# A change to a kernel

A Trainium2 kernel in raw Bass. Each change is traced through the code before it is run; then its result is given, and at the end why.

## The inputs

From the reference program:

~~~python
D_MODEL = 1024
BATCH = 1
SEQ = 256
DEPTH = 2
D_MIX = D_MODEL
RET_HEADS = 4
RET_HEAD_DIM = 128
RET_WIDTH = RET_HEADS * RET_HEAD_DIM
RET_CHUNK = 128
GDN_HEADS = 4
GDN_HEAD_DIM = 128
GDN_WIDTH = GDN_HEADS * GDN_HEAD_DIM
GDN_CHUNK = 64
CONV_K = 5
D_FF = 2816
MEM_LEN = 256
XATTN_HEADS = 4
XATTN_HEAD_DIM = D_MODEL // XATTN_HEADS
ROPE_BASE = 10000.0
NORM_EPS = 1e-6
N_SUBLAYERS = 4
IN_COLS = 4 * RET_WIDTH + 4 * GDN_WIDTH + 4 * GDN_HEADS
IN_SPLITS = (RET_WIDTH, 2 * RET_WIDTH, 3 * RET_WIDTH, 4 * RET_WIDTH,
             4 * RET_WIDTH + 3 * GDN_WIDTH, 4 * RET_WIDTH + 4 * GDN_WIDTH,
             4 * RET_WIDTH + 4 * GDN_WIDTH + 2 * GDN_HEADS)
DEPTH_2 = 1
SSM_EXPAND = 2
SSM_D_INNER = SSM_EXPAND * D_MODEL
SSM_HEAD_DIM = 64
SSM_N_HEADS = SSM_D_INNER // SSM_HEAD_DIM
SSM_N_GROUPS = 4
SSM_D_STATE = 128
SSM_CONV = 4
SSM_CHUNK = 128
SSM_CONV_DIM = SSM_D_INNER + 2 * SSM_N_GROUPS * SSM_D_STATE
ATT_HEAD_DIM = 128
ATT_HEADS_PER_GROUP = 4
def setup_inputs(seed=0):
    out = dict(first_inputs(seed))
    for name, value in second_inputs(seed + 1).items():
        if name != "x":
            out[name + "_2"] = value
    return out
def setup_inputs(seed=0):
    import zlib
    import numpy as np
    out = dict(_drawn_inputs(seed))
    spreads = {}
    factors = {'gdn_norm': 3.676,
     'norm_mix_2': 3.123,
     'b_gate_2': 22.393,
     'conv_b_2': 8.0,
     'd_skip_2': 30.528,
     'ssm_norm_2': 5.119,
     'norm_ffn_2': 3.335}
    for name, (base, spread) in spreads.items():
        noise = np.random.default_rng([zlib.crc32(name.encode()), seed]).standard_normal(out[name].shape)
        drawn = base * np.exp(spread * noise) if base else spread * noise
        out[name] = __import__('jax').numpy.asarray(drawn.astype(out[name].dtype))
    for name, factor in factors.items():
        out[name] = (out[name] * factor).astype(out[name].dtype)
    return out
~~~

## The kernel

This version passes the check below. Parts that the changes do not touch are left out, as marked.

~~~python
from contextlib import ExitStack
import numpy as np
import concourse.bass as bass
from concourse import mybir
F32 = mybir.dt.float32
F32R = mybir.dt.float32r
I32 = mybir.dt.int32
AF = mybir.ActivationFunctionType
ALU = mybir.AluOpType
AX = mybir.AxisListType.X
P = 128
SEQ = 256
# ... lines 13 to 30 left out
TWO_PI = 2.0 * np.pi
BASE, LEVELS = 16, 3
FIRST_LEVEL, LAST_LEVEL = 4, 6
C_IDENT, C_ONES, C_UI, C_LI = 0, 128, 256, 384
# ... lines 35 to 41 stand in the diff
    c[:, C_IDENT:C_IDENT + P] = np.eye(P)
    c[:, C_ONES:C_ONES + P] = 1.0
    c[:, C_UI:C_UI + P] = i[None, :] >= i[:, None]
    c[:, C_LI:C_LI + P] = i[None, :] <= i[:, None]
    n = np.arange(SEQ)
    for t in range(NT):
        c[:, C_REL + t * SEQ:C_REL + (t + 1) * SEQ] = n[None, :] - (i[:, None] + t * P)
    inv = (10000.0 ** (-np.arange(0, P, 2, dtype=np.float32) / np.float32(P))).astype(np.float32)
    c[:, C_INV] = np.concatenate([inv, inv])
    c[:, C_INV + 1] = np.where(i < 64, -1.0, 1.0)
    direction, half = (i % 32) // 4 % 2, i % 2
    for d in range(2):
        for h in range(2):
# ... lines 55 to 60 stand in the diff
    m = np.zeros((P, LEVELS, 2, P), np.float32)
    for l in range(LEVELS):
        s = BASE << l
        same = (i[:, None] // (2 * s) == i[None, :] // (2 * s)) & (i[:, None] // s != i[None, :] // s)
# ... lines 65 to 67 left out
def attention_masks():
    m = np.zeros((P, 3, NT, SEQ), np.float32)
    k = np.arange(SEQ)
    for g, (window, dil) in enumerate(((128, 1), (512, 4), (2048, 16))):
        for t in range(NT):
            dist = (np.arange(P) + t * P)[:, None] - k[None, :]
            ok = (dist >= 0) & (dist % dil == 0) & (dist <= window)
            m[:, g, t] = np.where(ok, 0.0, -1e30)
    return m.reshape(P, 3 * NT * SEQ)
def rope_tables():
    half = np.arange(64, dtype=np.float32)
    inv = (np.float32(10000.0) ** (-half / np.float32(64))).astype(np.float32)
    ang = (np.arange(SEQ, dtype=np.float32)[None, :] * inv[:, None]).astype(np.float64)
    cos, sin = np.cos(ang), np.sin(ang)
    return np.concatenate([np.concatenate([cos, cos]), np.concatenate([-sin, sin])], axis=1).astype(np.float32)
# ... lines 83 to 85 left out
    def count(self, name, k=1):
        self.n[name] = self.n.get(name, 0) + k
        return self.n[name]
# ... lines 89 to 92 left out
def build(nc, a, out):
    ctx = ExitStack()
    with ctx:
        def sb(name, shape, dt=F32):
            return ctx.enter_context(nc.sbuf_tensor(name, shape, dt))
# ... lines 98 to 101 left out
        sems = Sems()
        whi = [sb(f"whi{i}", [P, UNIT], F32R) for i in range(RING)]
        land0 = nc.sbuf_base
        sb("landing", [P, LAND * UNIT])
        raw = [nc.alloc_sbuf_tensor_at(f"raw{i}", [P, UNIT], F32, offset=land0 + 4 * UNIT * i) for i in range(LAND)]
        wlo = [nc.alloc_sbuf_tensor_at(f"wlo{i}", [P, UNIT], F32R, offset=land0 + 4 * UNIT * i) for i in range(LAND)]
        x = sb("x", [P, NT, D])
        u_base = nc.sbuf_base
        sb("u_region", [P, 4096])
        uT = [nc.alloc_sbuf_tensor_at(("uT_hi", "uT_lo")[i], [P, KT, SEQ], F32R, offset=u_base + 8192 * i) for i in range(2)]
        inverse = [nc.alloc_sbuf_tensor_at(f"inverse{i}", [P, 16, P], F32, offset=u_base + 8192 * i) for i in range(2)]
        mT = [sb("memT_hi", [P, KT, SEQ], F32R), sb("memT_lo", [P, KT, SEQ], F32R)]
        h_base = nc.sbuf_base
        sb("h_region", [P, 2048])
        hT = [nc.alloc_sbuf_tensor_at(("hT_hi", "hT_lo")[i], [P, 4, SEQ], F32R, offset=h_base + 4096 * i) for i in range(2)]
        lowerT = nc.alloc_sbuf_tensor_at("lowerT", [P, 16, P], F32, offset=h_base)
        rows = sb("rows", [P, 3, D])
        cst = sb("cst", [P, C_LEN])
        lvl = sb("lvl", [P, 2 * LEVELS * P], mybir.dt.bfloat16)
        msk4 = sb("msk4", [P, 4, P], mybir.dt.bfloat16)
        small = sb("small", [P, 488])
        st = sb("st", [P, 64])
        A = 15616
        arena_base = nc.sbuf_base
        arena = sb("arena", [P, A])
        bank = [ctx.enter_context(nc.psum_tensor(f"bank{i}", [P, 512], F32)) for i in range(8)]
        ident = cst[:, C_IDENT:C_IDENT + P]
        ones = cst[:, C_ONES:C_ONES + P]
        UI = cst[:, C_UI:C_UI + P]
        LI = cst[:, C_LI:C_LI + P]
        def view(off, *dims):
            n = int(np.prod(dims))
# ... lines 134 to 141 left out
        h_last = [nc.alloc_sbuf_tensor_at(("h_last_hi", "h_last_lo")[i], [P, 2, SEQ], F32R, offset=arena_base + 4 * (3072 + 512 * i))
# ... lines 143 to 191 left out
        pxT = [view(7216 + 512 * i, 2, 256) for i in range(2)]
        S_LG, S_AL, S_DT, S_GN, S_CV, S_AB = 0, 8, 16, 24, 152, 212
        S_LEN = 340
# ... lines 195 to 200 stand in the diff
        xdt = view(5144, NT, 512)
        xdec = view(6168, 512)
        btok = view(6680, P)
# ... lines 204 to 208 left out
        gs = view(11264, 2, 192)
# ... lines 210 to 239 left out
        def _(sp):
# ... lines 241 to 243 left out
            sp.dma_start(cst[:, 0:P], a["cst"][:, 0:P]).then_inc(sems["ident_in"], 16)
# ... lines 245 to 247 left out
            sp.dma_start(cst[:, P:], a["cst"][:, P:]).then_inc(sems["cst_in"], 16)
            sp.dma_start(posi, a["pos"].to_broadcast((P, SEQ))).then_inc(sems["pos_in"], 16)
# ... lines 250 to 259 left out
        def _(pool):
            p = Prog(pool)
            def masks_of(l):
                for h in range(HEADS):
# ... lines 264 to 269 left out
                    pool.tensor_tensor(LM[h].rearrange("p (a b) d -> p a b d", a=2), LT[h].rearrange("p (a b) d -> p a b d", a=2),
                                       m[:, :, None, :].to_broadcast((P, 2, 2, P)), ALU.mult).then_inc(sems["level"], 1)
# ... lines 272 to 275 left out
            mix0 = [L * LAYER_UNITS + FFN_UNITS for L in range(DEPTH)]
            for n in range(N_UNITS):
                pool.wait_ge(sems["w_hi"], p.count("w_hi"))
                for c in range(0, UNIT, UNIT // 4):
                    k = slice(c, c + UNIT // 4)
                    r = pool.tensor_tensor(wlo[n % LAND][:, k], raw[n % LAND][:, k], whi[n % RING][:, k].bitcast(F32),
                                           ALU.subtract)
                r.then_inc(sems["w_lo"], 1)
                if n == 8:
                    pool.wait_ge(sems["cst_in"], 16)
                    for i, m in enumerate((UI, UI, LI, LI)):
# ... lines 287 to 300 left out
        def _(act):
            p = Prog(act)
            state = {"split": 0, "row": 0}
            def fn(o, i, f, **k):
                return act.activation(o, i, f, **k)
            def split(k=1):
                for _ in range(k):
# ... lines 308 to 314 left out
                    fn(whi[s][:], raw[b][:], AF.Copy).then_inc(sems["w_hi"], 1)
# ... lines 316 to 318 left out
            def row():
                r = state["row"]
                if r < N_ROWS:
                    act.dma_start(rows[:, r % 3, :], a["rows"][r:r + 1, :].to_broadcast((P, D)))\
# ... lines 323 to 359 left out
            def u_hi(t):
                for h in range(2):
                    b = 4 + 2 * t + h
                    act.wait_ge(sems[f"act_bank{b}"], p.count(f"act_bank{b}"))
                    fn(uT[0][:, 4 * h:4 * h + 4, t * P:(t + 1) * P], bank[b][:, :].rearrange("p (a b) -> p a b", a=4), AF.Copy)\
# ... lines 365 to 377 left out
            def hi_parts(dst, banks):
                for n, b in enumerate(banks):
                    act.wait_ge(sems[f"act_bank{b}"], p.count(f"act_bank{b}"))
                    fn(dst[0][:, 2 * n:2 * n + 2, :], bank[b][:, :].rearrange("p (a b) -> p a b", a=2), AF.Copy)\
                        .then_inc(sems["hi_part"], 1)
            def ffn(u0, memory=False, late=None):
                for c in range(CH):
# ... lines 385 to 403 left out
                    fn(h_slot(c, 0), bank[b[0]][:, :].rearrange("p (a b) -> p a b", a=2), AF.Copy).then_inc(sems["h_hi"], 1)
# ... lines 405 to 418 left out
            def rotary_tables():
# ... lines 420 to 425 left out
                fn(cosT[:, :], cosT[:, :], AF.Copy, scale=-2.0, bias=1.0).then_inc(sems["trig"], 1)
# ... lines 427 to 431 left out
            def memory_scaled(t, b0):
                act.wait_ge(sems["mem_recip"], p.count("mem_recip"))
                act.wait_ge(sems["h_lo"], L * 2 * CH + t + 2)
# ... lines 435 to 437 left out
            def memory_hi(t, b0):
                for h in range(2):
                    b = b0 + h
                    act.wait_ge(sems[f"act_bank{b}"], p.count(f"act_bank{b}"))
                    fn(mT[0][:, 4 * h:4 * h + 4, t * P:(t + 1) * P], bank[b][:, :].rearrange("p (a b) -> p a b", a=4), AF.Copy)\
                        .then_inc(sems["mem_hi"], 1)
            for L in range(DEPTH):
                base = L * LAYER_UNITS
                if L == 0:
# ... lines 447 to 458 left out
                if L == 0:
                    row()
                    act.dma_start(small[:, 0:S_LEN], a["small"][0]).then_inc(sems["small_in"], 16)
                ffn(base, True, None if L else rotary_tables)
# ... lines 463 to 466 left out
                def tok_out(j, b):
# ... lines 468 to 473 left out
                    if j < 2:
                        fn(rv[:, j, :], bank[b][:, :], AF.Copy).then_inc(sems["tok_out"], 1)
                    else:
# ... lines 477 to 482 stand in the diff
                for h in range(HEADS):
                    act.wait_ge(sems["ret_arg"], p.count("ret_arg"))
                    fn(dret[h], dret[h], AF.Exp).then_inc(sems["ret_decay"], 1)
# ... lines 486 to 519 left out
                def swap(j):
# ... lines 521 to 523 left out
                    if j >= 2:
                        act.wait_ge(sems["rotated"], p.count("rotated"))
                    fn(sw[j % 2][0:64], bv[64:128], AF.Copy)
                    fn(sw[j % 2][64:128], bv[0:64], AF.Copy).then_inc(sems["swapped"], 1)
                    split_to(u + 1)
                def decay(h):
                    act.wait_ge(sems["decay_arg"], p.count("decay_arg"))
# ... lines 531 to 536 stand in the diff
                fn(gat[:, :, 40:48], gat[:, :, 40:48], AF.Exp).then_inc(sems["col_decay"], 1)
                decay(0)
                decay(1)
                swap(2)
                swap(3)
                p.skip("rotated", 2)
# ... lines 543 to 548 left out
                def memory_out(n):
# ... lines 550 to 552 left out
                    fn(kx[:, 2 * n:2 * n + 2, :], bank[b][:, :].rearrange("p (a b) -> p a b", a=2), AF.Copy)\
                        .then_inc(sems[f"act_read{b}"], 1)
                    split_to(u + 1)
                def values_out(pr, t):
# ... lines 557 to 561 left out
                    fn(vx_pair[pr][:, :, t, :], bank[b][:, :].rearrange("p (a b) -> p a b", a=2), AF.Copy)\
# ... lines 563 to 565 left out
                for l in range(FIRST_LEVEL, LAST_LEVEL + 1):
                    for h in range(HEADS):
                        b = product_bank[h]
                        act.wait_ge(sems[f"act_bank{b}"], p.count(f"act_bank{b}"))
                        fn(DT[h], bank[b][:, :].rearrange("p (a b) -> p a b", a=4), AF.Copy)\
# ... lines 571 to 577 left out
                for j in range(4):
                    b = product_bank[j]
                    act.wait_ge(sems[f"act_bank{b}"], p.count(f"act_bank{b}"))
                    fn((ktok if j < 2 else vtok)[:, j % 2, :], bank[b][:, :], AF.Copy).then_inc(sems[f"act_read{b}"], 1)
# ... lines 582 to 588 left out
                for h in range(HEADS):
                    b = step_bank(1, h)
                    act.wait_ge(sems[f"act_bank{b}"], p.count(f"act_bank{b}"))
                    fn(LM[h][:, 0:2, :], bank[b][:, 0:256].rearrange("p (a b) -> p a b", a=2), AF.Copy)\
# ... lines 593 to 616 left out
                def query_out(h):
                    u = m0 + 28 + h
                    act.wait_ge(sems["unit_done"], p.value("unit_done", u + 1))
                    fn(qx[:, 2 * h:2 * h + 2, :], bank[h][:, :].rearrange("p (a b) -> p a b", a=2), AF.Copy)\
# ... lines 621 to 623 left out
                def exponentials_x(h):
                    act.wait_ge(sems["xmax"], p.count("xmax"))
                    nm = st[:, 12 + 2 * h:14 + 2 * h]
                    fn(nm, nm, AF.Copy, scale=-1.0 / 16)
# ... lines 628 to 637 left out
                def probs_out_x(h):
                    b = (0, 1, 4, 5)[h]
                    act.wait_ge(sems[f"act_bank{b}"], p.count(f"act_bank{b}"))
                    fn(pxT[h % 2], bank[b][:, :].rearrange("p (a b) -> p a b", a=2), AF.Copy)\
                        .then_inc(sems[f"act_read{b}"], 1)
                def head_hi_x(h):
                    act.wait_ge(sems[f"act_bank{4 + h}"], p.count(f"act_bank{4 + h}"))
                    fn(uT[0][:, 2 * h:2 * h + 2, :], bank[4 + h][:, :].rearrange("p (a b) -> p a b", a=2), AF.Copy)\
                        .then_inc(sems["hi_part"], 1)
                split_to(m0 + 28)
                for t in range(NT):
# ... lines 649 to 652 left out
                    fn(qtok_pair[:, :, t, :], bank[t][:, :].rearrange("p (a b) -> p a b", a=2), AF.Copy).then_inc(sems["q_tok"], 1)
                split_to(m0 + 30)
                for h in range(2):
                    act.wait_ge(sems[f"act_bank{h}"], p.count(f"act_bank{h}"))
                    fn(qx[:, 2 * h:2 * h + 2, :], bank[h][:, :].rearrange("p (a b) -> p a b", a=2), AF.Copy)\
# ... lines 658 to 685 left out
                if L == 0:
# ... lines 687 to 697 left out
            fn(wdt[0], small[:, Z_WD:Z_WD + 256], AF.Copy).then_inc(sems["wdt_hi"], 1)
# ... lines 699 to 723 left out
            fn(small[:, Z_AL:Z_AL + 32], small[:, Z_AL:Z_AL + 32], AF.Exp)
            act.wait_ge(sems["gate_in"], p.count("gate_in"))
            fn(gs[:, :, 160:192], gs[:, :, 160:192], AF.Exp, scale=-1.0)
# ... lines 727 to 732 stand in the diff
            conv_in(0, 1)
            conv_silu(0, 0)
            conv_in(0, 2)
# ... lines 736 to 741 left out
            for g in range(SSM_GROUPS):
                for c in range(2):
                    b = (1, 7)[c]
                    act.wait_ge(sems[f"act_bank{b}"], p.count(f"act_bank{b}"))
                    fn(xs[:, c, :], bank[b][:, :], AF.Copy).then_inc(sems["xs_out"], 1)
# ... lines 747 to 756 left out
                fn(Ssb, bank[0][:, :], AF.Copy).then_inc(sems["act_read0"], 1)
                for hp in range(4):
                    if hp == 2 and g < SSM_GROUPS - 1:
                        conv_in(g + 1, 1)
                    elif hp == 2:
# ... lines 762 to 764 left out
                    fn(Eb[hp % 2], Eb[hp % 2], AF.Exp).then_inc(sems["ssm_decay"], 1)
# ... lines 766 to 775 left out
            def swap(pr, j):
# ... lines 777 to 779 left out
                if pr or j >= 2:
                    act.wait_ge(sems["rotated"], p.count("rotated"))
                fn(sw2[j % 2][0:64], bv[64:128], AF.Copy)
                fn(sw2[j % 2][64:128], bv[0:64], AF.Copy).then_inc(sems["swapped"], 1)
                split_to(u + 1)
            def value_out(pr, g):
                u = att0 + 9 * pr + 6 + g
                act.wait_ge(sems["unit_done"], p.value("unit_done", u + 1))
                fn(va[:, g], half2((6, 7, 6)[g]), AF.Copy).then_inc(sems["tok_out"], 1)
# ... lines 789 to 805 left out
            def probs_out():
                for g in range(3):
                    b = (6, 7, 0)[g]
                    act.wait_ge(sems[f"act_bank{b}"], p.count(f"act_bank{b}"))
                    fn(PTb[:, g], half2(b), AF.Copy).then_inc(sems["probs_T"], 1)
            def head_out(pr, hh):
                act.wait_ge(sems["act_bank3"], p.count("act_bank3"))
                fn(hT[0][:, 2 * pr + hh, :], bank[3][:, 0:SEQ], AF.Copy).then_inc(sems["hi_part"], 1)
# ... lines 814 to 843 left out
            p.skip("rotated", 2)
# ... lines 845 to 847 left out
            for n in range(4):
                act.wait_ge(sems["mixed"], p.count("mixed"))
                fn(uT[0][:, 2 * n:2 * n + 2, :], mixed[:, 2 * n:2 * n + 2, :], AF.Copy).then_inc(sems["hi_part"], 1)
# ... lines 851 to 858 left out
        def _(dve):
# ... lines 860 to 875 left out
            def u_lo(t, h):
# ... lines 877 to 879 left out
                tt(uT[1][o], bank[b][:, :].rearrange("p (a b) -> p a b", a=4), uT[0][o].bitcast(F32), ALU.subtract)\
# ... lines 881 to 919 left out
            def lo_parts(dst, banks):
                for n, b in enumerate(banks):
                    dve.wait_ge(sems["hi_part"], p.count("hi_part"))
                    k = slice(2 * n, 2 * n + 2)
                    tt(dst[1][:, k, :], bank[b][:, :].rearrange("p (a b) -> p a b", a=2), dst[0][:, k, :].bitcast(F32),
                       ALU.subtract).then_inc(sems[f"dve_read{b}"], 1)
            def ffn(memory=False, tables=None):
                for c in range(CH):
# ... lines 928 to 940 left out
                    tt(h_slot(c, 1), bank[b[0]][:, :].rearrange("p (a b) -> p a b", a=2), h_slot(c, 0).bitcast(F32),
                       ALU.subtract).then_inc(sems["h_lo"], 1)
                    if memory and c == 1:
# ... lines 944 to 949 stand in the diff
                dve.wait_ge(sems["pos_in"], p.count("pos_in", 16))
                dve.drain()
                raw_angle, raw_turns = bank[6][:, 0:SEQ], bank[7][:, 0:SEQ]
                dve.tensor_copy(raw_angle, posi)
                dve.drain()
                ts(raw_angle, raw_angle, cst[:, C_INV:C_INV + 1], None, ALU.mult)
# ... lines 956 to 958 left out
                ts(turns, raw_turns, 12582912.0, None, ALU.subtract)
                dve.drain()
                c1 = 6.28125
                c2 = float(np.float32(np.round((TWO_PI - c1) * 2 ** 20) / 2 ** 20))
                c3 = float(np.float32(TWO_PI - c1 - c2))
# ... lines 964 to 966 left out
                ts(angle, raw_angle, float(np.float32(3.1415925)), float(np.float32(-3.1415925)), ALU.min, ALU.max)\
# ... lines 968 to 979 left out
            def memory_lo(t, b0):
                for h in range(2):
                    o = (slice(None), slice(4 * h, 4 * h + 4), slice(t * P, (t + 1) * P))
                    dve.wait_ge(sems["mem_hi"], p.count("mem_hi"))
                    tt(mT[1][o], bank[b0 + h][:, :].rearrange("p (a b) -> p a b", a=4), mT[0][o].bitcast(F32), ALU.subtract)\
                        .then_inc(sems[f"dve_read{b0 + h}"], 1)
            for L in range(DEPTH):
                base = L * LAYER_UNITS
                if L == 0:
# ... lines 989 to 997 left out
                ffn(True, None if L else rotary_angles)
                if L == 0:
                    dve.wait_ge(sems["trig"], p.count("trig"))
                    ts(sinT[:, :], sinT[:, :], cst[:, C_INV + 1:C_INV + 2], None, ALU.mult)
# ... lines 1002 to 1006 left out
                tt(ab[1], small[:, S_AB:S_AB + P], ab[0].bitcast(F32), ALU.subtract).then_inc(sems["ab_lo"], 1)
                rel = cst[:, C_REL:C_REL + 512].rearrange("p (a b) -> p a b", a=2)
                for h in range(HEADS):
# ... lines 1010 to 1012 left out
                    tt(dret[h], dret[h], sw[h % 2], ALU.subtract).then_inc(sems["ret_arg"], 1)
# ... lines 1014 to 1025 left out
                def rotate(j):
# ... lines 1027 to 1029 left out
                    tt(bv, bv, cosT[:, None, :].to_broadcast((P, 2, SEQ)), ALU.mult)
                    tt(sw[j % 2], sw[j % 2], sinT[:, None, :].to_broadcast((P, 2, SEQ)), ALU.mult)
                    dve.drain()
                    tt(dst, bv, sw[j % 2], ALU.add).then_inc(sems["rotated"], 1)
# ... lines 1034 to 1041 left out
                def decay_arg(h):
                    b = (3, 4, 7, 7)[h]
                    dve.wait_ge(sems[f"dve_bank{b}"], p.count(f"dve_bank{b}"))
                    for i in range(4):
                        c, dr = i % 2, i // 2
                        r = ts(DT[h][:, i, :], bank[b][:, i * P:(i + 1) * P], gat[:, c, 24 + 4 * dr + h:25 + 4 * dr + h],
                               0.0, ALU.subtract, ALU.min)
# ... lines 1049 to 1065 left out
                def ret_center(t):
# ... lines 1067 to 1071 left out
                    stt(ot, m[:, :, None].to_broadcast((P, 4, P)), -1.0 / P, ot, ALU.mult, ALU.add)\
# ... lines 1073 to 1081 left out
                dtb = small[:, S_DT:S_DT + 8][:, None, :].to_broadcast((P, 2, 8))
# ... lines 1083 to 1098 left out
                tt(gat[:, :, 0:8], gat[:, :, 0:8], gat[:, :, 8:16], ALU.add)
                ts(gat[:, :, 16:24], gat[:, :, 16:24], 1.0, None, ALU.add)
                dve.drain()
                stt(gat[:, :, 0:8], gat[:, :, 0:8], -1.0, st[:, 32:40][:, None, :].to_broadcast((P, 2, 8)),
# ... lines 1103 to 1108 stand in the diff
                dve.tensor_copy(gat[:, :, 24:32], bc[:, :, 0:8])
                dve.drain()
                tt(gat[:, :, 40:48], bc[:, :, 8:16], gat[:, :, 24:32], ALU.subtract).then_inc(sems["dve_read2"], 1)
                dve.drain().then_inc(sems["cs_cols"], 1)
# ... lines 1113 to 1135 left out
                lane = [cst[:, C_LANE + i:C_LANE + i + 1] for i in range(6)]
# ... lines 1137 to 1141 left out
                for j in range(BASE - 1):
# ... lines 1143 to 1146 left out
                    tt(w, lane_lower[:, j + 1:BASE, j:j + 1].to_broadcast(shape), lane_inv[:, j:j + 1, 0:j + 1].to_broadcast(shape),
                       ALU.mult)
                    dve.drain()
                    tt(o, o, w, ALU.subtract)
# ... lines 1151 to 1164 left out
                for l in range(FIRST_LEVEL, LAST_LEVEL + 1):
                    for h in range(HEADS):
                        b = update_bank[h]
                        dve.wait_ge(sems[f"dve_bank{b}"], p.count(f"dve_bank{b}"))
                        for dr in range(2):
                            o = blocks(transposed(h, dr), l, 1 - dr)
                            r = tt(o, o, compact(bank[b], dr, l), ALU.subtract)
# ... lines 1172 to 1177 left out
                        elif l < LAST_LEVEL:
                            b = product_bank[h]
                            dve.wait_ge(sems[f"dve_bank{b}"], p.count(f"dve_bank{b}"))
                            for dr in range(2):
                                o = blocks(plain(h, dr), l, dr)
                                r = tt(o, o, compact(bank[b], dr, l), ALU.subtract)
# ... lines 1184 to 1187 left out
                for t in range(NT):
                    z = osb[:, t, 512:1024].rearrange("p (h d) -> p h d", h=4)
                    tt(z, z, small[:, S_GN:S_GN + P][:, None, :].to_broadcast((P, 4, P)), ALU.mult)
# ... lines 1191 to 1200 left out
                for h in range(HEADS):
# ... lines 1202 to 1204 left out
                    for dr in range(2):
                        cB = 1 - dr
                        eg = gat[:, cB, 32 + 4 * dr + h:33 + 4 * dr + h]
                        r = stt(LT[h][:, 2 + dr, :], bank[b][:, dr * P:(dr + 1) * P], eg, vtok[:, cB, hc], ALU.mult, ALU.subtract)
# ... lines 1209 to 1214 left out
                for t in range(NT):
# ... lines 1216 to 1220 left out
                    tt(ot, ot, st[:, 12 + 4 * t:16 + 4 * t][:, :, None].to_broadcast((P, 4, P)), ALU.mult)
# ... lines 1222 to 1259 left out
                def head_lo_x(h):
                    dve.wait_ge(sems["hi_part"], p.count("hi_part"))
                    tt(uT[1][:, 2 * h:2 * h + 2, :], bank[4 + h][:, :].rearrange("p (a b) -> p a b", a=2),
                       uT[0][:, 2 * h:2 * h + 2, :].bitcast(F32), ALU.subtract).then_inc(sems[f"dve_read{4 + h}"], 1)
# ... lines 1264 to 1279 left out
            tt(wdt[1], small[:, Z_WD:Z_WD + 256], wdt[0].bitcast(F32), ALU.subtract).then_inc(sems["wdt_lo"], 1)
# ... lines 1281 to 1284 left out
            tt(gs[:, :, 0:32], dtr, small[:, Z_DT:Z_DT + 32][:, None, :].to_broadcast((P, 2, 32)), ALU.add)\
                .then_inc(sems["dve_read4"], 1)
            dve.drain()
            stt(gs[:, :, 160:192], gs[:, :, 0:32], -1.0, gs[:, :, 0:32], ALU.mult, ALU.max)
            ts(gs[:, :, 0:32], gs[:, :, 0:32], 0.0, None, ALU.max).then_inc(sems["gate_in"], 1)
# ... lines 1290 to 1315 left out
            for g in range(SSM_GROUPS):
                if g == 0:
                    dve.wait_ge(sems["softplus"], p.count("softplus"))
                    dve.drain()
                    tt(gs[:, :, 0:32], gs[:, :, 0:32], gs[:, :, 160:192], ALU.add)
                    dve.drain()
                    stt(gs[:, :, 32:64], gs[:, :, 0:32], -1.0, small[:, Z_AL:Z_AL + 32][:, None, :].to_broadcast((P, 2, 32)),
                        ALU.mult, ALU.mult).then_inc(sems["g_ready"], 1)
                    dve.wait_ge(sems["dve_bank1"], p.count("dve_bank1"))
# ... lines 1325 to 1332 stand in the diff
                tt(cbm.rearrange("p (a b) -> p a b", a=2), bank[0][:, 0:256].rearrange("p (a b) -> p a b", a=2),
                   UI[:, None, :].to_broadcast((P, 2, P)), ALU.mult)
                dve.tensor_copy(btok, bank[0][:, 256:384]).then_inc(sems["dve_read0"], 1)
                if g == 0:
# ... lines 1337 to 1339 left out
                def bc8(off, c):
                    return gs[:, c, off + 8 * g:off + 8 * g + 8][:, :, None].to_broadcast((P, 8, 64))
# ... lines 1342 to 1349 left out
                for hp in range(4):
                    b = 4 + hp % 2
                    E = Eb[hp % 2]
                    dve.wait_ge(sems[f"dve_bank{b}"], p.count(f"dve_bank{b}"))
                    if hp >= 2:
                        dve.wait_ge(sems["m_used"], p.count("m_used"))
                    for i in range(4):
                        c, h = i % 2, 8 * g + 2 * hp + i // 2
                        r = ts(E[:, i, :], bank[b][:, i * P:(i + 1) * P], gs[:, c, 64 + h:65 + h], 0.0, ALU.subtract, ALU.min)
# ... lines 1359 to 1362 left out
                    tt(E2, E2, cbm[:, None, :].to_broadcast((P, 2, 256)), ALU.mult).then_inc(sems["m_ready"], 1)
                p.skip("m_used", 1)
                ds8 = small[:, Z_DS + 8 * g:Z_DS + 8 * g + 8][:, :, None].to_broadcast((P, 8, 64))
# ... lines 1366 to 1386 left out
            def rotate(pr, j):
                g, kind = j // 2, j % 2
                dve.wait_ge(sems["swapped"], p.count("swapped"))
                tt(rt2[j % 2], half2(qk_bank[pr][j]), cosT[:, None, :].to_broadcast((P, 2, SEQ)), ALU.mult)\
                    .then_inc(sems[f"dve_read{qk_bank[pr][j]}"], 1)
                tt(sw2[j % 2], sw2[j % 2], sinT[:, None, :].to_broadcast((P, 2, SEQ)), ALU.mult)
                dve.drain()
                tt((qa, ka)[kind][:, g], rt2[j % 2], sw2[j % 2], ALU.add).then_inc(sems["rotated"], 1)
            def head_lo(pr, hh):
                dve.wait_ge(sems["hi_part"], p.count("hi_part"))
                tt(hT[1][:, 2 * pr + hh, :], bank[3][:, 0:SEQ], hT[0][:, 2 * pr + hh, :].bitcast(F32), ALU.subtract)\
# ... lines 1398 to 1402 left out
            for pr in range(2):
# ... lines 1404 to 1415 left out
                tt(gat[:, :, 18:24], gat[:, :, 12:18], gat[:, :, 0:6], ALU.subtract)
# ... lines 1417 to 1422 left out
                tt(by_pattern(gat[:, :, 24:30]), by_pattern(gat[:, :, 18:24]), M[:, :, None, :].to_broadcast((P, 2, 3, 2)),
                   ALU.subtract).then_inc(sems["lse_rel"], 1)
# ... lines 1425 to 1430 left out
                tt(by_pattern(gat[:, :, 6:12]), by_pattern(gat[:, :, 6:12]), Z[:, :, None, :].to_broadcast((P, 2, 3, 2)),
# ... lines 1432 to 1461 left out
            for half in range(2):
# ... lines 1463 to 1469 left out
                for n in (2 * half, 2 * half + 1):
                    dve.wait_ge(sems["hi_part"], p.count("hi_part"))
                    k = slice(2 * n, 2 * n + 2)
                    tt(uT[1][:, k, :], mixed[:, k, :], uT[0][:, k, :].bitcast(F32), ALU.subtract).then_inc(sems["mixed_lo"], 1)
# ... lines 1474 to 1497 left out
        def _(pe):
            p = Prog(pe)
            state = {"unit": 0, "ffn": 0}
            last_reader = {}
            def acquire(b, reader):
                if reader is None:
                    return
                if b in last_reader:
                    pe.wait_ge(sems[last_reader[b]], p.count(last_reader[b]))
                last_reader[b] = f"{reader}_read{b}" if reader in ("act", "dve") else reader
# ... lines 1508 to 1516 left out
            def proj_T(b, reader, src, wait=False, between=None):
                if wait:
                    pe.wait_ge(sems[last_reader[b]], p.count(last_reader[b]))
                    del last_reader[b]
                acquire(b, reader)
                w = unit()
                for j in range(2):
                    for k in range(KT):
                        c = slice(k * 256 + j * P, k * 256 + (j + 1) * P)
                        r = mm3(bank[b][:, j * SEQ:(j + 1) * SEQ], (w[0][:, c], w[1][:, c]),
                                (src[0][:, k, :], src[1][:, k, :]), k == 0, k == KT - 1)
                    if between and j == 0:
                        between()
                r.then_inc(sems["unit_done"], 1)
# ... lines 1531 to 1613 left out
            def lo_phase(w, b, t, half, late=False):
                n = 4 + 2 * t + half
                pe.wait_ge(sems[f"dve_read{n}"], p.count(f"dve_read{n}"))
                del last_reader[n]
# ... lines 1618 to 1667 left out
            def split_ready(banks=(4, 5, 6, 7)):
                for b in banks:
                    pe.wait_ge(sems[f"dve_read{b}"], p.count(f"dve_read{b}"))
                    del last_reader[b]
            def memory_transposes(t, b0):
                pe.wait_ge(sems["mem_u"], p.count("mem_u", 2))
                for h in range(2):
                    last_reader[b0 + h] = f"dve_read{b0 + h}"
# ... lines 1676 to 1679 left out
            def ffn(memory=False):
# ... lines 1681 to 1693 left out
                for c in range(1, CH):
# ... lines 1695 to 1712 left out
                    if c < CH - 2:
                        h_ready()
                        if c == 1:
                            for b in (0, 1):
                                last_reader.pop(b, None)
# ... lines 1718 to 1725 left out
            def part_ready(b):
                pe.wait_ge(sems[f"dve_read{b}"], p.count(f"dve_read{b}"))
                del last_reader[b]
            pe.wait_ge(sems["ident_in"], 16)
            for L in range(DEPTH):
                ffn(True)
                if L == 0:
                    pe.wait_ge(sems["cst_in"], 16)
                first_pair((0, 1), ("tok_out", "tok_out"))
                for j in range(2):
                    proj_T(2 + j, "conv", uT)
# ... lines 1737 to 1743 left out
                for j in range(2, 4):
                    proj_T(2 + j, "conv", uT)
# ... lines 1746 to 1749 left out
                for j in range(4, 6):
                    proj_T(2 + j, "conv", uT)
# ... lines 1752 to 1764 left out
                def ret_out(h):
                    b = (1, 6)[h % 2]
                    pe.wait_ge(sems[f"dve_read{b}"], p.count(f"dve_read{b}"))
                    del last_reader[b]
# ... lines 1769 to 1773 left out
                            r.then_inc(sems[f"dve_bank{3 + t}"], 1)
                    if h < 2:
                        r.then_inc(sems["st_used"], 1)
# ... lines 1777 to 1788 stand in the diff
                    for i in range(4):
                        c = i % 2
                        ck = slice(c * P, (c + 1) * P)
# ... lines 1792 to 1794 left out
                proj_T(0, "rotated", uT)
                proj_T(1, "rotated", uT)
                pe.wait_ge(sems["g_ready"], p.count("g_ready"))
                acquire(2, "dve")
                for c in range(2):
                    o = c * 16
                    pe.matmul(bank[2][:, o:o + 4], UI, gat[:, c, 0:4], start=True, stop=True)
# ... lines 1802 to 1810 stand in the diff
                proj_T(7, "rotated", uT)
                proj_tok(0, "tok_out", uT)
                pe.wait_ge(sems["rotated"], p.count("rotated", 3))
                for b in (1, 6, 7):
                    del last_reader[b]
                ret_scores(0)
                ret_scores(1)
                decay_sums(2)
# ... lines 1819 to 1825 left out
                decay_sums(3)
# ... lines 1827 to 1854 left out
                for l in range(FIRST_LEVEL, LAST_LEVEL + 1):
# ... lines 1856 to 1865 left out
                    for h in range(HEADS):
                        b = product_bank[h]
                        pe.wait_ge(sems[f"act_read{b}"], p.count(f"act_read{b}"))
                        del last_reader[b]
# ... lines 1870 to 1893 left out
                for b in product_bank:
                    pe.wait_ge(sems[f"act_read{b}"], p.count(f"act_read{b}"))
                    del last_reader[b]
                pe.wait_ge(sems[f"dve_read{update_bank[3]}"], p.count(f"dve_read{update_bank[3]}"))
                del last_reader[update_bank[3]]
# ... lines 1899 to 1907 left out
                for h in range(HEADS):
                    b0, b = step_bank(0, h), step_bank(1, h)
                    pe.wait_ge(sems[f"dve_read{b0}"], p.count(f"dve_read{b0}"))
                    del last_reader[b0]
# ... lines 1912 to 1917 left out
                for h in range(HEADS):
                    b0, b = step_bank(1, h), step_bank(2, h)
                    pe.wait_ge(sems[f"act_read{b0}"], p.count(f"act_read{b0}"))
                    del last_reader[b0]
# ... lines 1922 to 1937 left out
                for h in range(HEADS):
                    b0, b = step_bank(3, h), step_bank(4, h)
                    pe.wait_ge(sems[f"dve_read{b0}"], p.count(f"dve_read{b0}"))
                    del last_reader[b0]
# ... lines 1942 to 1956 left out
                def xscores(h):
                    pe.wait_ge(sems[f"act_read{h}"], p.count(f"act_read{h}"))
                    del last_reader[h]
# ... lines 1960 to 1974 left out
                def xhead(h):
                    b = (0, 1, 4, 5)[h]
                    pe.wait_ge(sems[f"act_read{b}"], p.count(f"act_read{b}"))
                    del last_reader[b]
# ... lines 1979 to 1984 left out
                def query_T():
                    pe.wait_ge(sems["q_tok"], p.count("q_tok", 2))
                    for h in range(2):
                        del last_reader[h]
# ... lines 1989 to 1996 left out
                proj_T(2, "act", uT, False, query_T)
                xscores(0)
                proj_T(3, "act", uT, False, lambda: xscores(1))
# ... lines 2000 to 2027 left out
            def step_sums():
                pe.wait_ge(sems["g_ready"], p.count("g_ready"))
                acquire(1, "dve")
                for c in range(2):
# ... lines 2032 to 2037 stand in the diff
            for g in range(SSM_GROUPS):
                if g:
                    proj_pair(z_bank, "tok_out", uT)
# ... lines 2041 to 2057 left out
                    x_transposes(1)
                x_transposes(0)
                if g:
                    last_channels()
# ... lines 2062 to 2075 stand in the diff
                acquire(0, "act")
                pe.matmul(bank[0][:, :], btok, xdec, start=True, stop=True).then_inc(sems["act_bank0"], 1)
                proj_T(conv_bank[1], "conv" if g < SSM_GROUPS - 1 else "dve", uT)
# ... lines 2079 to 2082 left out
                def diagonal(hp):
                    pe.wait_ge(sems["m_ready"], p.count("m_ready"))
                    for c in range(2):
                        for q in range(2):
                            h = 2 * hp + q
                            r = pe.matmul(bank[(1, 7)[c]][:, h * 64:(h + 1) * 64], Eb[hp % 2][:, 2 * q + c, :],
                                          xdt[:, c, h * 64:(h + 1) * 64], start=True, stop=True)
                        if hp == 3:
                            r.then_inc(sems[f"dve_bank{(1, 7)[c]}"], 1)
                    if hp < 3:
                        r.then_inc(sems["m_used"], 1)
                    if hp + 2 < 4:
                        row_sums(hp + 2)
                diagonal(0)
                diagonal(1)
                proj_T(conv_bank[2], "conv" if g < SSM_GROUPS - 1 else "dve", uT, False, lambda: diagonal(2))
# ... lines 2099 to 2117 left out
            def head_out(hh):
                pe.wait_ge(sems["probs_T"], p.count("probs_T", 3))
                for b in (6, 7, 0):
                    del last_reader[b]
# ... lines 2122 to 2127 left out
            for j in range(3, 6):
                proj_T(qk_bank[0][j], "dve", uT)
            for pr in range(2):
                proj_tok(6, "tok_out", uT)
                pe.wait_ge(sems["rotated"], p.count("rotated", 6))
# ... lines 2133 to 2136 left out
                for n in range(4):
                    if n == 2:
                        pe.wait_ge(sems["tok_out"], p.count("tok_out", 2))
                        for b in (6, 7):
                            del last_reader[b]
# ... lines 2142 to 2145 left out
                    proj_T(gate_bank[n] if pr else qk_bank[1][n], "gates_out" if pr else "dve", uT)
                head_out(1)
                for n in range(4, 8 if pr else 6):
                    proj_T(gate_bank[n % 4] if pr else qk_bank[1][n], "gates_out" if pr else "dve", uT)
            pe.wait_ge(sems["gates_out"], p.count("gates_out", 4))
            for b in gate_bank:
                del last_reader[b]
# ... lines 2153 to 2185 left out
def pack(v):
    f = {k: np.asarray(t) for k, t in v.items()}
    w = np.empty((N_UNITS, P, UNIT), np.float32)
# ... lines 2189 to 2204 left out
    def ffn(g, u, d):
        pair(np.concatenate([g[:, 0:256], u[:, 0:256]], axis=1))
        for c in range(1, CH):
            k = slice(c * 256, (c + 1) * 256)
            pair(np.concatenate([g[:, k], u[:, k]], axis=1))
# ... lines 2210 to 2212 left out
    small = np.zeros((DEPTH, P, 340), np.float32)
# ... lines 2214 to 2294 left out
    return run(nc, [arrays], core_ids=[0]).results[0]["out"]
~~~

## The check

Each version is built for the chip and then run in the instruction-level simulator with its race detector on. The run must end, and the outputs must be finite and agree with the reference within bounds. A version can fail by a data race, a semaphore race, a deadlock, NaN or inf, wrong values, a read of memory that it has not written, or a refusal by the build. The simulator fills memory that was never written with NaN and refuses most reads of bytes that still belong to an earlier tile.

## Change 1, to the kernel above

~~~diff
--- before.py
+++ after.py
@@ -35,7 +35,8 @@
 C_REL = 512
 C_INV = 1024
 C_LANE = 1026
-C_LEN = 1032
+C_SEL = 1032
+C_LEN = 1064
 def shape_constants():
     c = np.zeros((P, C_LEN), np.float32)
     i = np.arange(P)
@@ -55,6 +56,7 @@
             c[:, C_LANE + 2 * d + h] = (direction == d) & (half == h)
     for h in range(2):
         c[:, C_LANE + 4 + h] = half == h
+    c[:, C_SEL:C_SEL + 32] = (i[:, None] % 32 == np.arange(32)[None, :]) & (i[:, None] < 64)
     return c
 def level_masks():
     i = np.arange(P)
@@ -195,6 +197,9 @@
         cosT = sb("cosT", [P, SEQ])
         sinT = sb("sinT", [P, SEQ])
         gat = sb("gat", [P, 2, 48])
+        sel = sb("sel", [64, 32], F32R)
+        run = sb("run", [64, 2, SEQ], F32R)
+        run_ssm = nc.alloc_sbuf_tensor_at("run_ssm", [64, SEQ], F32R, offset=arena_base + 4 * 11680)
         cout2 = [view(1536 * i, 6, 256) for i in range(2)]
         zg = [view((3096, 10240)[i], NT, 512) for i in range(2)]
         xs = view(4120, NT, 512)
@@ -477,6 +482,9 @@
                         fn(osb[:, :, (j - 2) * 256:(j - 1) * 256], bv, AF.Silu).then_inc(sems["tok_out"], 1)
                     split_to(u + 1)
                 act.wait_ge(sems["small_in"], p.count("small_in", 16))
+                if L == 0:
+                    act.wait_ge(sems["cst_in"], p.count("cst_in", 16))
+                    fn(sel[:, :], cst[0:64, C_SEL:C_SEL + 32], AF.Copy)
                 fn(ab[0], small[:, S_AB:S_AB + P], AF.Copy).then_inc(sems["ab_hi"], 1)
                 tok_out(0, 0)
                 tok_out(1, 1)
@@ -531,6 +539,8 @@
                     fn(DT[h], DT[h], AF.Exp).then_inc(sems["decay"], 1)
                 swap(0)
                 conv_out(2)
+                act.wait_ge(sems["run_raw"], p.count("run_raw"))
+                fn(run[0:8, :, :], bank[4][0:8, :].rearrange("p (a b) -> p a b", a=2), AF.Copy).then_inc(sems["run_hi"], 1)
                 swap(1)
                 act.wait_ge(sems["cs_cols"], p.count("cs_cols"))
                 fn(gat[:, :, 32:40], gat[:, :, 24:32], AF.Exp)
@@ -727,6 +737,8 @@
             act.drain()
             fn(gs[:, :, 160:192], gs[:, :, 160:192], AF.Ln, bias=1.0).then_inc(sems["softplus"], 1)
             conv_in(0, 0)
+            act.wait_ge(sems["run_raw"], p.count("run_raw"))
+            fn(run_ssm[0:32, :], bank[1][0:32, P:3 * P], AF.Copy).then_inc(sems["run_hi"], 1)
             act.wait_ge(sems["cs_cols"], p.count("cs_cols"))
             fn(gs[:, :, 96:128], gs[:, :, 64:96], AF.Exp)
             fn(gs[:, :, 128:160], gs[:, :, 128:160], AF.Exp).then_inc(sems["col_decay"], 1)
@@ -944,6 +956,7 @@
                         memory_recip()
             dve.memset(st[:, 60:61], EPS)
             dve.memset(st[:, 61:62], 4 * EPS)
+            dve.memset(run[:, :, :].bitcast(F32), 0.0)
             dve.memset(st[:, 0:60], 0.0).then_inc(sems["eps_set"], 1)
             def rotary_angles():
                 dve.wait_ge(sems["cst_in"], p.count("cst_in", 16))
@@ -1103,6 +1116,9 @@
                     ALU.mult, ALU.mult).then_inc(sems["g_ready"], 1)
                 dve.reciprocal(gat[:, :, 16:24], gat[:, :, 16:24])
                 rotate(0)
+                dve.wait_ge(sems["run_hi"], p.count("run_hi"))
+                tt(run[32:40, :, :], bank[4][0:8, :].rearrange("p (a b) -> p a b", a=2), run[0:8, :, :].bitcast(F32), ALU.subtract)\
+                    .then_inc(sems["run_lo"], 1)
                 rotate(1)
                 dve.wait_ge(sems["dve_bank2"], p.count("dve_bank2"))
                 bc = bank[2][:, 0:32].rearrange("p (t c) -> p t c", t=2)
@@ -1325,8 +1341,12 @@
                     bc = bank[1][:, 0:128].rearrange("p (t c) -> p t c", t=2)
                     dve.tensor_copy(gs[:, :, 64:96], bc[:, :, 0:32])
                     dve.drain()
-                    tt(gs[:, :, 128:160], bc[:, :, 32:64], gs[:, :, 64:96], ALU.subtract).then_inc(sems["dve_read1"], 1)
+                    tt(gs[:, :, 128:160], bc[:, :, 32:64], gs[:, :, 64:96], ALU.subtract)
                     dve.drain().then_inc(sems["cs_cols"], 1)
+                    dve.wait_ge(sems["run_hi"], p.count("run_hi"))
+                    tt(run_ssm[32:64, :], bank[1][0:32, P:3 * P], run_ssm[0:32, :].bitcast(F32), ALU.subtract)\
+                        .then_inc(sems["dve_read1"], 1)
+                    dve.drain().then_inc(sems["run_lo"], 1)
                     convolve(0, 0)
                     convolve(0, 1)
                 dve.wait_ge(sems["dve_bank0"], p.count("dve_bank0"))
@@ -1777,12 +1797,23 @@
                 def decay_sums(h):
                     b = (3, 4, 7, 7)[h]
                     acquire(b, "dve")
-                    for i in range(4):
-                        c, dr = i % 2, i // 2
-                        r = pe.matmul(bank[b][:, i * P:(i + 1) * P],
-                                      gat[:, c, 4 * dr + h:4 * dr + h + 1].to_broadcast((P, P)), (UI, LI)[dr],
-                                      start=True, stop=True)
+                    for dr in range(2):
+                        i = 4 * dr + h
+                        r = pe.matmul(bank[b][:, dr * SEQ:(dr + 1) * SEQ], sel[0:40, i:i + 1].to_broadcast((40, P)),
+                                      run[0:40, dr, :], start=True, stop=True)
                     r.then_inc(sems[f"dve_bank{b}"], 1)
+                def running_sums():
+                    acquire(4, "run_lo")
+                    for dr in range(2):
+                        for c in range(2):
+                            o = dr * SEQ + c * P
+                            r = pe.matmul(bank[4][0:8, o:o + P], gat[:, c, 0:8], (UI, LI)[dr], start=True, stop=True)
+                    r.then_inc(sems["run_raw"], 1)
+                def first_decays():
+                    pe.wait_ge(sems["run_lo"], p.count("run_lo"))
+                    last_reader.pop(4)
+                    decay_sums(0)
+                    decay_sums(1)
                 def key_products(h):
                     b = (5, 2)[h % 2]
                     acquire(b, "dve")
@@ -1802,9 +1833,8 @@
                     pe.matmul(bank[2][:, o + 4:o + 8], LI, gat[:, c, 4:8], start=True, stop=True)
                     r = pe.matmul(bank[2][:, o + 8:o + 16], ones, gat[:, c, 0:8], start=True, stop=True)
                 r.then_inc(sems["dve_bank2"], 1)
-                decay_sums(0)
-                decay_sums(1)
-                proj_T(6, "rotated", uT)
+                running_sums()
+                proj_T(6, "rotated", uT, False, first_decays)
                 pe.wait_ge(sems["qk_unit"], p.count("qk_unit", 4))
                 key_products(0)
                 key_products(1)
@@ -2032,6 +2062,9 @@
                     pe.matmul(bank[1][:, c * 64:c * 64 + 32], UI, gs[:, c, 32:64], start=True, stop=True)
                     r = pe.matmul(bank[1][:, c * 64 + 32:c * 64 + 64], ones, gs[:, c, 32:64], start=True, stop=True)
                 r.then_inc(sems["dve_bank1"], 1)
+                for c in range(2):
+                    r = pe.matmul(bank[1][0:32, (c + 1) * P:(c + 2) * P], gs[:, c, 32:64], UI, start=True, stop=True)
+                r.then_inc(sems["run_raw"], 1)
             proj_T(conv_bank[0], "conv", uT, False, steps_by_token)
             proj_T(conv_bank[1], "conv", uT, False, step_sums)
             proj_T(conv_bank[2], "conv", uT)
@@ -2062,14 +2095,16 @@
                 def row_sums(hp):
                     b = 4 + hp % 2
                     acquire(b, "dve")
-                    for i in range(4):
-                        c, h = i % 2, 8 * g + 2 * hp + i // 2
-                        r = pe.matmul(bank[b][:, i * P:(i + 1) * P], gs[:, c, 32 + h:33 + h].to_broadcast((P, P)), UI,
+                    for q in range(2):
+                        h = 8 * g + 2 * hp + q
+                        r = pe.matmul(bank[b][:, q * SEQ:(q + 1) * SEQ], sel[:, h:h + 1].to_broadcast((64, P)), run_ssm[:, :],
                                       start=True, stop=True)
                     r.then_inc(sems[f"dve_bank{b}"], 1)
                 proj_T(conv_bank[0], "conv" if g < SSM_GROUPS - 1 else "dve", uT, False, None if g else last_channels)
                 if g == 2:
                     transposes(ysb, (3, 6, 1, 7), "y_ready", (3, 1))
+                if g == 0:
+                    pe.wait_ge(sems["run_lo"], p.count("run_lo"))
                 row_sums(0)
                 row_sums(1)
                 pe.wait_ge(sems["x_dt"], p.count("x_dt"))
~~~

### Trace

1. The hunks, in order.
- Constants: `C_SEL = 1032`, `C_LEN` becomes 1064. `cst` gains 32 columns, with `c[:, C_SEL:C_SEL + 32]` filled for rows below 64.
- Buffers: `sel` [64,32] F32R, `run` [64,2,256] F32R, and `run_ssm` [64,256] F32R placed at arena word 11680.
- ACT, mixer: waits `cst_in`, then writes `sel`. After `conv_out(2)` it waits `run_raw`, copies bank 4 rows 0:8 to `run[0:8]`, and increments `run_hi`.
- ACT, SSM: waits `run_raw`, copies `bank[1][0:32, P:3 * P]` to `run_ssm[0:32]`, and increments `run_hi`.
- DVE: memset of `run`. The low part goes to `run[32:40]` with `run_lo`. In the SSM, `dve_read1` moves to the new subtract and `run_lo` sits on a drain.
- PE, mixer: `decay_sums` uses `sel` and `run`. New `running_sums` and `first_decays`; the latter runs inside `proj_T(6, ...)`.
- PE, SSM: `step_sums` gains two matmuls into bank 1 and `run_raw`. `row_sums` reads `sel` and `run_ssm`, with a `run_lo` wait at g = 0.

2. Constants. Columns 1032..1063 fit in 1064. `cst_in` covers `cst[:, P:]`, so it brings the new columns. ACT waits for it before `fn(sel[:, :], cst[0:64, ...])`. For row k and column m the value is 1 when k % 32 = m, so column 5 is set at rows 5 and 37.

3. Space. The named growth per partition is 128 + 128 + 2048 = 2304 bytes. `RING`, `LAND` and `UNIT` are left out, so no total can be formed. `run_ssm` covers arena words 11680..11935. `gs` covers 11264..11647 and `zg[1]` 10240..11263, so neither meets it. Views among the omitted lines 204 to 208 cannot be judged.

4. Is the new mixer product the old one? `running_sums` gives out[m, n] = sum over k of gat[k,c,m]·UI[k,n] at column dr·256 + c·128. For dr = 1 it uses LI. `decay_sums` h = 0, dr = 0 uses column 0 of `sel`, which adds rows 0 and 32. For h = 3, dr = 1 it uses column 7, which adds rows 7 and 39. Both lie inside 0:40. Columns dr·256 + c·128 equal the old i·128 with i = 2·dr + c, which is the layout `decay_arg` reads. The F32R high part plus remainder carries the value, as elsewhere in the kernel. The values agree.

5. Who writes `run[0:40]`? Rows 0:8 come from ACT and rows 32:40 from DVE. Rows 8:32 come from `dve.memset(run[:, :, :].bitcast(F32), 0.0)`, which precedes `eps_set`. These rows meet zero weights and are finite. The memset writes through an F32 view, and the Trainium skill does not say whether the builder objects to an F32R matmul over such bytes. Zero is exact in either format.

6. Operand legality. The subtract `tt(run[32:40, ...], bank[4][0:8, ...], run[0:8, ...])` has one PSUM and one SBUF input, so it respects the limit of one PSUM tensor input. It is also no instruction with two SBUF inputs in different quadrants. Its output starts at partition 32. In the SSM the output is `[32:64]`. The matmuls write 256 fp32 columns each, inside one bank.

7. Mixer handshake on bank 4. PE: `r.then_inc(sems["run_raw"], 1)`. ACT waits, copies and increments `run_hi`. DVE waits `run_hi`, subtracts and increments `run_lo`. PE waits `run_lo` in `first_decays`, pops bank 4, then `decay_sums(1)` writes it. Each engine's turn on bank 4 is chained. Counts are 1 for L = 0, 2 for L = 1 and 3 in the SSM, on each engine.

8. Can that chain deadlock? DVE reaches the `run_hi` wait after `rotate(0)`, which needs `swap(0)`. ACT does `swap(0)` before the `run_raw` wait. PE issued `proj_T(0)` and `running_sums` before the middle of `proj_T(6)`. Nothing in that chain waits on unit 6. It closes as far as the printed lines go; the body of `conv_out` is left out.

9. Does `acquire(4, "run_lo")` now wait for a sufficient `conv` count? Bank 4 is acquired before bank 3, so the count it draws comes one lower than before if both still list `conv`. In the old order bank 6 was also acquired after only part of the sequence, so omitted waits or transitive order through ACT may cover it. The increments of `conv` and most of lines 1737 to 1764 are left out. This stays open and carries no verdict.

10. `sel` before its PE read. ACT writes `sel`, later issues the `run` copy carrying `run_hi`, DVE answers with `run_lo`, and PE waits on it. The skill page on PSUM gives the ScalarE queue as strict FIFO. For L = 1, ACT overwrites `run[0:8]` only after a second `run_raw`, which PE issues after the first layer's `decay_sums`. Closed.

11. SSM layout. `row_sums` puts head q at columns q·256, with `run_ssm` columns c·128 inside. The old i = 2q + c gives the same. At g = 3, hp = 3, q = 1, h = 31: rows 31 and 63 are added. All 64 rows are written, 0:32 by ACT and 32:64 by DVE. Values agree.

12. SSM bank 1, PE against DVE. PE now runs:
 `r = pe.matmul(bank[1][:, c * 64 + 32:...], ones, ...)` with c = 1
 `r.then_inc(sems["dve_bank1"], 1)`
 `for c in range(2): r = pe.matmul(bank[1][0:32, (c + 1) * P:(c + 2) * P], ...)`
 `r.then_inc(sems["run_raw"], 1)`
DVE runs `dve.wait_ge(sems["dve_bank1"], ...)`, then `dve.tensor_copy(gs[:, :, 64:96], bc[:, :, 0:32])`, a drain, and the subtract reading `bc[:, :, 32:64]`. Is anything between those reads and the two new matmuls? DVE's `run_hi` wait comes only after both reads, and PE waits for nothing after `dve_bank1`. The bytes are disjoint: DVE reads columns 0:128, PE writes 128:384. The bank is the same, and partitions 0:32 are in both. The Trainium skill's PSUM page says that a TensorE write and a VectorE read in one bank × quadrant collide even on disjoint columns, and that the guard must be by bank × quadrant. Before the change the `dve_bank1` increment sat on PE's last bank 1 matmul in this function, so this exposure is new.

13. Does timing tend to avoid it? The semaphore releases DVE when the sixth matmul completes, with two 128-column matmuls following directly on PE. DVE has been waiting since just after `g_ready`. Overlap is the natural schedule, and no edge forbids it.

14. SSM bank 1, ACT against DVE. ACT waits only `run_raw` and reads `bank[1][0:32, P:3 * P]`. DVE may still be in the `bc` copy or its subtract. `cs_cols` is waited on by ACT after that read, not before. This is a second unordered pair on bank 1, quadrant 0, and the same page counts reads against reads as collisions.

15. The rest of the SSM. DVE's subtract from bank 1 follows `run_hi`, and `dve_read1` is on it, so the next acquire of bank 1 is late enough. `run_lo` rides a drain, and PE waits for it at g = 0 before `row_sums(0)`. No cycle: ACT gives `run_hi` before needing `cs_cols`, and DVE gives `cs_cols` before needing `run_hi`.

16. Weighing. Arithmetic, counts and layout hold. The fault met first is bank 1 in `step_sums`: `dve_bank1` releases DVE while PE goes on writing the bank, followed by the ACT read beside the DVE reads. Bank 4 in the mixer is chained properly, apart from the open `conv` count. The forecast is an unordered pair of accesses, a PSUM bank conflict. The remaining doubt is whether the detector flags disjoint columns of one bank.

Verdict before the run: it fails with a data race (chance of passing: 30 in 100).

### Result

The version failed with a data race.

~~~text
PsumBankConflict: PSUM bank conflict (core 0): DVE READ(bank1) and the earlier PE WRITE(bank1) both use PSUM bank 1, partitions 0-31, and nothing orders them: the earlier instruction is PE instruction #7048 and engine DVE is only synchronized with PE instructions through #7046.
Prior Instruction I-15072 :  PE Matmult out=[dt.float32@bank1_set+256:[[512, 32], [1, 128]]] in=[dt.float32@cst_set+256:[[1064, 128], [1, 128]], dt.float32@arena_set+11488:[[15616, 128], [1, 32]]] start_tensor_calc=True stop_tensor_calc=True tile_size=(128, 32) tile_position=(0, 0)  update:S[run_raw]++1
Current Instruction I-6438 : DVE TensorCopy wait:S[dve_bank1]>=15 out=[dt.float32@arena_set+11328:[[15616, 128], [192, 2], [1, 32]]] in=[dt.float32@bank1_set:[[512, 128], [64, 2], [1, 32]]] 
~~~

## Trying a fix

Step 12 found this. DVE's `TensorCopy`, released by `dve_bank1` at 15, knows PE only through #7046; #7048, incrementing `run_raw`, writes bank 1 on partitions 0-31. Step 14's ACT read needs the same cure: one increment after all writes, then DVE, ACT and DVE in turn.

~~~diff
--- before.py
+++ after.py
@@ -738,7 +738,6 @@
             fn(gs[:, :, 160:192], gs[:, :, 160:192], AF.Ln, bias=1.0).then_inc(sems["softplus"], 1)
             conv_in(0, 0)
-            act.wait_ge(sems["run_raw"], p.count("run_raw"))
+            act.wait_ge(sems["cs_cols"], p.count("cs_cols"))
             fn(run_ssm[0:32, :], bank[1][0:32, P:3 * P], AF.Copy).then_inc(sems["run_hi"], 1)
-            act.wait_ge(sems["cs_cols"], p.count("cs_cols"))
             fn(gs[:, :, 96:128], gs[:, :, 64:96], AF.Exp)
             fn(gs[:, :, 128:160], gs[:, :, 128:160], AF.Exp).then_inc(sems["col_decay"], 1)
@@ -2062,8 +2061,7 @@
                     pe.matmul(bank[1][:, c * 64:c * 64 + 32], UI, gs[:, c, 32:64], start=True, stop=True)
                     r = pe.matmul(bank[1][:, c * 64 + 32:c * 64 + 64], ones, gs[:, c, 32:64], start=True, stop=True)
-                r.then_inc(sems["dve_bank1"], 1)
                 for c in range(2):
                     r = pe.matmul(bank[1][0:32, (c + 1) * P:(c + 2) * P], gs[:, c, 32:64], UI, start=True, stop=True)
-                r.then_inc(sems["run_raw"], 1)
+                r.then_inc(sems["dve_bank1"], 1)
             proj_T(conv_bank[0], "conv", uT, False, steps_by_token)
             proj_T(conv_bank[1], "conv", uT, False, step_sums)
~~~

`dve_bank1` now follows all six sums and both new matmuls. DVE's drain raises `cs_cols` after its two reads, ACT copies and raises `run_hi`, and DVE subtracts, so no two engines share bank 1. DVE gives `cs_cols` before it needs `run_hi`, so no cycle arises. `run_raw` loses one increment and one wait together. The left-out views near `run_ssm` and the later use of the arena remain the main risk. Chance of passing: 82 in 100.

The patched version passed the check.

The run confirms that the order is accepted and the outputs agree; it was not on a chip. The forecast's "all six sums and both new matmuls" is false: four sums and two new matmuls make six in all. The patch cures the fault and keeps the change. Given up are DVE's reads beside the new matmuls and ACT's copy beside those reads, which one bank forbids anyway. Neither hunk was tested alone. The printed lines show no other place to mend.

## Why change 1 failed

The deciding rule is in the message and the Trainium skill's PSUM page: accesses by two engines must be ordered per bank and quadrant, whatever the columns. In the passing kernel the increment stood on PE's last bank 1 write of `step_sums`.

A chip would be harmed where the accesses overlap: the page reports `PSUM_COLLISION` and wrong read data. This kernel was not run on a chip.

The trace in hindsight. The forecast of the trace was right, and by the real cause. Step 12 decided it.

Step 13 is false in "when the sixth matmul completes". `step_sums` issues one `UI` and one `ones` matmul for each of two c, so the increment is on the fourth. The conclusion does not depend on that number. Step 6's "The matmuls write 256 fp32 columns each" holds for `decay_sums` and `row_sums` only: those of `running_sums` and the two added to `step_sums` write 128 each, still inside one bank.

The second fault of step 14 follows from the printed waits. The message does not name it, and the patched version removes it by putting ACT's copy behind `cs_cols`. Step 15's order of `run_hi` before `cs_cols` is thereby reversed on ACT, still without a cycle.

Step 9 rested on left-out `conv` lines. The patched version keeps that mixer order, so the simulator accepts it. Step 5's F32 memset under an F32R matmul and step 3's unsummed space also stand in the patched version, so the build accepts both.

To carry over. When matmuls are appended to a PSUM bank after the increment that releases its reader, and both touch one 32-partition quadrant, check that the reader waits for the last of them or that they wait for the reader, even if the columns are disjoint. Check also that two reading engines sharing that bank and quadrant are ordered against each other.
